# A change to a kernel

A Trainium2 kernel in Tile. Each change is traced through the code before it is run; then its result is given, and at the end why.

## The inputs

From the reference program:

~~~python
D_MODEL = 1024
BATCH = 1
SEQ = 512
DEPTH = 1
GRID_W = 64
N_HEADS = 8
HEAD_DIM = 64
ATTN_WIDTH = N_HEADS * HEAD_DIM
CONV_WIDTH = D_MODEL // 2
CONV_K = 3
WIN_ROWS_MAX = 8
WIN_COLS = 16
Q_COL_BLOCK = 16
KEY_COL_SPAN = 32
D_FF = 4 * D_MODEL
EPS = 1e-6
NEG_INF = -1e30
PROJ_SPLITS = [ATTN_WIDTH, ATTN_WIDTH, ATTN_WIDTH, CONV_WIDTH, CONV_WIDTH, CONV_WIDTH, D_MODEL]
PROJ_WIDTH = 3 * ATTN_WIDTH + 3 * CONV_WIDTH + 2 * D_MODEL
DEPTH_2 = 2
N_A_LAYERS = DEPTH_2 // 2
N_B_LAYERS = DEPTH_2 - N_A_LAYERS
D_FF_2 = 2816
RMS_EPS = 1e-6
RWKV_HEAD = 64
RWKV_HEADS = D_MODEL // RWKV_HEAD
DECAY_LORA = 64
AAA_LORA = 64
GATE_LORA = 128
GN_EPS = 64e-5
ATT_HEAD = 64
Q_HEADS = D_MODEL // ATT_HEAD
KV_HEADS = 4
GROUP = Q_HEADS // KV_HEADS
WINDOW = 128
BLOCK = 128
KV_WIDTH = KV_HEADS * ATT_HEAD
MASK_VALUE = -1e30
_drawn_inputs = setup_inputs
def setup_inputs(seed=0):
    out = dict(first_inputs(seed))
    for name, value in second_inputs(seed + 1).items():
        if name != "x":
            out[name + "_2"] = value
    return out
def setup_inputs(seed=0):
    import zlib
    import numpy as np
    out = dict(_drawn_inputs(seed))
    spreads = {}
    factors = {'q_norm_g': 8.0,
     'k_norm_g': 8.0,
     'rwkv_w1_2': 8.0,
     'rwkv_w2_2': 8.0,
     'rwkv_gn_b_2': 3.492,
     'attn_b_q_2': 8.0}
    for name, (base, spread) in spreads.items():
        noise = np.random.default_rng([zlib.crc32(name.encode()), seed]).standard_normal(out[name].shape)
        drawn = base * np.exp(spread * noise) if base else spread * noise
        out[name] = __import__('jax').numpy.asarray(drawn.astype(out[name].dtype))
    for name, factor in factors.items():
        out[name] = (out[name] * factor).astype(out[name].dtype)
    return out
~~~

## The kernel

This version passes the check below. Parts that the changes do not touch are left out, as marked.

~~~python
import bisect
import heapq
import math
from contextlib import ExitStack
import numpy as np
import concourse.bass as bass
import concourse.tile as tile
from concourse import mybir
from concourse._compat import with_exitstack
F32 = mybir.dt.float32
F32R = mybir.dt.float32r
I32 = mybir.dt.int32
AF = mybir.ActivationFunctionType
ALU = mybir.AluOpType
AX = mybir.AxisListType
PSUM = bass.MemoryType.PSUM
P = 128
T = 512
D = 1024
DC = D // P
NEG = -1e30
NA = 58
WARM = 6
KEEP = 3
SLACKS = {"gn_task": 6.0, "prep": 2.5, "scan_task": 2.0}
GROUPS = ((0, 7), (7, 15), (15, 22))
BANKS = {"m": 4, "t": 4}
URGENT = {"task": 1000, "gn_task": 1000, "run": 1000}
_VEC = {}
def _vec_layout():
    col = 0
    for name, n in [
        ("norm1_g", 8), ("norm2_g", 8), ("norm_g", 96), ("conv_w", 12), ("qk_g", 2), ("mu", 48),
        ("a0", 8), ("k_k", 8), ("k_a", 8), ("r_k", 8), ("gn_g", 8), ("gn_b", 8), ("kv_norm_g", 8),
        ("b_k", 2), ("b_q", 8), ("b_o", 8),
    ]:
        _VEC[name] = col
        col += n
    return col
NVEC = _vec_layout()
C_ID, C_ONES, C_BONES, C_UBLK, C_MA, C_SWA, C_SEL = 0, 128, 256, 384, 512, 640, 896
NCST = C_SEL + 1
R_BV, R_SINK = 0, 256
NROW = R_SINK + 16
class _Lane:
    def __init__(self):
        self.s, self.e = [], []
    def place(self, ready, dur):
        s, e = self.s, self.e
        i, t = bisect.bisect_right(e, ready), ready
        if i < len(s) and s[i] <= t:
            t, i = e[i], i + 1
        first, begin = i, t
        while i < len(s) and s[i] - t < dur:
            dur -= s[i] - t
            t, i = e[i], i + 1
        t += dur
        end = t
        if i > first or (first > 0 and e[first - 1] >= begin):
            if first > 0 and e[first - 1] >= begin:
                first -= 1
                begin = s[first]
            end = max(t, e[i - 1])
        s[first:i] = [begin]
        e[first:i] = [end]
        return t
class _Emit:
    SLACK = 1.1
    RINGS = {"wr": 3, "wh": 5, "wl": 5}
    def __init__(self):
        self.now, self.q, self.n, self.inside = 0.0, [], 0, False
        self.seq, self.begun = {}, set()
        self.last = self.hot = 0.0
        self.lanes = {k: _Lane() for k in ("act", "vt", "gp", "hw", "dma")}
        self.w, self.r, self.slot, self.ring, self.banks = {}, {}, {}, {}, {k: [] for k in BANKS}
# ... lines 76 to 81 stand in the diff
        name = ap.tensor.name
        width = ap.ap[0][0]
        if ap.space == bass.MemoryType.DRAM or width < 512:
            return [name]
        c0 = ap.offset % width
        c1 = c0 + sum((n - 1) * s for s, n in ap.ap[1:])
        return [(name, i) for i in range(c0 * 2 // width, c1 * 2 // width + 1)]
    def ready(self, aps):
        return max((self.w.get(k, 0.0) for ap in aps for k in self.keys(ap)), default=0.0)
    def avail(self, aps):
        return max((self.slot.get(ap.tensor.name, 0.0) if ap.space == PSUM else self.ready([ap]) for ap in aps), default=0.0)
    def new(self, ap, tag):
        name, t = ap.tensor.name, 0.0
        if tag in self.RINGS:
            ring = self.ring.setdefault(tag, [])
            if len(ring) >= self.RINGS[tag]:
                t = self.r.get(ring[-self.RINGS[tag]], 0.0)
            ring.append(name)
        elif tag in BANKS:
            banks = self.banks[tag]
            if len(banks) == BANKS[tag]:
                old = min(banks, key=lambda n: self.r.get(n, 1e9))
                t = self.r.get(old, 0.0)
                banks.remove(old)
            banks.append(name)
        elif tag == "a" and self.slots is not None and self.slots:
            t = heapq.heappop(self.slots)
        self.slot[name] = t
        for k in self.keys(ap):
            self.w[k] = t
    def free(self, tiles, n):
        if self.slots is not None:
            for t in [self.r.get(ap.tensor.name, 0.0) for ap in tiles] + [self.now] * n:
                heapq.heappush(self.slots, t)
    def gate(self, outs, t):
        return max([t] + [self.seq.get(ap.tensor.tag, 0.0) for ap in outs if self.is_new(ap)])
    @staticmethod
    def is_dram(ap):
        return ap.space == bass.MemoryType.DRAM
    def is_new(self, ap):
        return not self.is_dram(ap) and ap.tensor.name not in self.begun
    def begin(self, outs, t):
        for ap in outs:
            if self.is_new(ap):
                self.begun.add(ap.tensor.name)
                self.seq[ap.tensor.tag] = max(self.seq.get(ap.tensor.tag, 0.0), t)
    def done(self, outs, aps, t, lat):
        for ap in aps:
            n = ap.tensor.name
            self.r[n] = max(self.r.get(n, 0.0), t)
        for ap in outs:
            for k in self.keys(ap):
                self.w[k] = max(self.w.get(k, 0.0), t + lat) if self.is_dram(ap) else t + lat
    def op(self, eng, name, outs, ins):
        n = 1
        for d in (ins[0] if name == "tensor_reduce" else outs[0]).shape[1:]:
            n *= d
        small = sum(ap.shape[-1] == 1 for ap in ins[1:] if len(ap.shape) == 2)
        if eng == "act":
            dur = (0.05 if ins[0].space == PSUM else 0.094) + n / 1200.0 + 0.093 * small
        elif eng == "gp":
            dur = 0.14 + n * (0.0021 if name == "tensor_tensor" else 0.0002 if name == "memset" else 0.0035)
        else:
            fast = name == "memset" or (name in ("tensor_scalar", "tensor_copy") and ins[0].space != PSUM)
            dur = 0.07 + n / (1920.0 if fast else 960.0) + 0.06 * (small > 0)
        ready = self.gate(outs, self.ready(outs + ins))
        t = self.lanes[eng].place(ready, dur)
        if self.urgent:
            t = min(t, ready + dur + 0.2)
        self.begin(outs, t - dur)
        self.done(outs, outs + ins, t, 0.1)
    def dma(self, out, in_):
        n = 4
        for d in out.shape:
            n *= d
        t = self.lanes["hw"].place(self.gate([out], self.ready([in_] if self.is_dram(out) else [out, in_])), 0.46)
        self.begin([out], t - 0.46)
        t = self.lanes["dma"].place(t + 0.6, n / 340e3 + 0.05)
        self.done([out], [out, in_], t, 1.4)
    def tile_time(self, out, lhsT, dur):
        rows, cols = (ap.ap[0][1] for ap in (lhsT, out))
        shape = (64 if rows == 64 else 32 if rows <= 32 else 128, 64 if cols == 64 else 32 if cols <= 32 else 128)
        pos = (lhsT.offset // lhsT.ap[0][0], out.offset // out.ap[0][0])
        if shape != self.shape:
            dur += 0.09
        elif pos != self.pos:
            dur *= 0.5
        self.shape, self.pos = shape, pos
        return dur
    def pe(self, out, ins, dur):
        start = max(self.now, self.avail([out] + ins))
        if start > self.last + 2.0:
            self.hot = start
# ... lines 175 to 188 stand in the diff
            wait = next(gen)
        except StopIteration:
            handle["done"] = True
            return
        finally:
            self.urgent = 0
        if isinstance(wait, float):
# ... lines 196 to 207 stand in the diff
                self._one()
            elif t <= self.now:
                break
            elif self.step():
                pass
# ... lines 213 to 220 stand in the diff
        while not cond():
            if (self.q and self.q[0][0] <= self.now) or not self.step(not self.q):
                self._one()
        self.inside = False
    def step(self, force=False):
        if self.back is None or self.stepping:
            return False
        if self.want is not None:
            ok = self.want() if callable(self.want) else (force or self.avail(self.want) <= self.now)
            if not ok:
                return False
        self.stepping, inside, self.inside = True, self.inside, False
        try:
            self.want = next(self.back)
        except StopIteration:
            self.back = self.want = None
        finally:
            self.stepping, self.inside = False, inside
        return True
    def run(self, gen):
        for want in gen:
            if callable(want):
                self.until(want)
            else:
                self.need(*want)
class _Engine:
    def __init__(self, em, tc, eng, name):
        self.em, self.tc, self.eng, self.name = em, tc, eng, name
    def __getattr__(self, op):
        fn = getattr(self.eng, op)
        def call(*args, **kw):
            named = [("out" if i == 0 else "in", v) for i, v in enumerate(args)] + list(kw.items())
            aps = [(k, v) for k, v in named if isinstance(v, bass.AP)]
            outs = [v for k, v in aps if k in ("out", "accum_out")]
            ins = [v for k, v in aps if k not in ("out", "accum_out")]
            if op == "dma_start":
                self.em.dma(outs[0], ins[0])
            else:
                self.em.op(self.name, op, outs, ins)
            if not self.em.urgent or op == "dma_start":
                return fn(*args, **kw)
            with self.tc.high_priority(offset=self.em.urgent):
# ... lines 263 to 265 left out
def tile_net(ctx: ExitStack, tc: tile.TileContext, a: dict, out: bass.AP, dbg=None, stop=None):
    nc = tc.nc
    dbg = dbg or {}
    cpool = ctx.enter_context(tc.tile_pool(name="cpool", bufs=1))
    apool = ctx.enter_context(tc.tile_pool(name="apool", bufs=NA))
    wpool = ctx.enter_context(tc.tile_pool(name="wpool", bufs=5))
    spool = ctx.enter_context(tc.tile_pool(name="spool", bufs=24))
    hpool = ctx.enter_context(tc.tile_pool(name="hpool", bufs=8))
    psum = ctx.enter_context(tc.tile_pool(name="psum", bufs=1, space=PSUM))
    dram = ctx.enter_context(tc.tile_pool(name="dram", bufs=1, space=bass.MemoryType.DRAM))
    uid = [0]
    def nm(s):
        uid[0] += 1
        return f"{s}{uid[0]}"
    live, peak = [0], [0]
    def A(dt=F32):
        live[0] += 1
        peak[0] = max(peak[0], live[0])
        t_ = apool.tile([P, T], dt, tag="a", name=nm("a"))
        em.new(t_, "a")
        return t_
    def free(*tiles, n=0):
        live[0] -= len(tiles) + n
        em.free(tiles, n)
    def room(n):
        return live[0] + n <= NA - KEEP
    def S():
        return spool.tile([P, 64], F32, tag="s", name=nm("s"))
    def H():
        return HX()[:, 0:256]
    def HX():
        return hpool.tile([P, 260], F32, tag="h", name=nm("h"))
    def PS(side=None):
        tag = "t" if (em.inside if side is None else side) else "m"
        t_ = psum.tile([P, T], F32, tag=tag, name=nm(tag), bufs=BANKS[tag])
        em.new(t_, tag)
        return t_
    def dump(name, ap):
        if name in dbg:
            dma(out=dbg[name], in_=ap)
    em = _Emit()
    vt, gp, act = _Engine(em, tc, nc.vector, "vt"), _Engine(em, tc, nc.gpsimd, "gp"), _Engine(em, tc, nc.scalar, "act")
    dma = _Engine(em, tc, nc.sync, "sync").dma_start
    MUL, ADD, SUB, MAX = ALU.mult, ALU.add, ALU.subtract, ALU.max
    HALF = (slice(0, 256), slice(256, 512))
    FULL = slice(0, 512)
# ... lines 312 to 317 stand in the diff
    bones = cst[:, C_BONES : C_BONES + 128]
    ublk = cst[:, C_UBLK : C_UBLK + 128]
    mA = cst[:, C_MA : C_MA + 128]
    swam = cst[:, C_SWA : C_SWA + 256]
    def V(name, i=0):
        c = _VEC[name] + i
        return vec[:, c : c + 1]
    def mm(out_, lhsT, rhs, start=True, stop=True):
        nc.tensor.matmul(out_, lhsT=lhsT, rhs=rhs, start=start, stop=stop)
        n = 1
# ... lines 328 to 342 stand in the diff
        if scale is None:
            act.activation(out=out_, in_=in_, func=AF.Copy)
        else:
            act.activation(out=out_, in_=in_, func=AF.Copy, scale=scale)
    def wload(src, n, rows=P, eng=None):
        raw = wpool.tile([P, 1024], F32, tag="wr", name=nm("wr"), bufs=3)
        hi = wpool.tile([P, 1024], F32R, tag="wh", name=nm("wh"))
        lo = wpool.tile([P, 1024], F32R, tag="wl", name=nm("wl"))
        for t_, tag in ((raw, "wr"), (hi, "wh"), (lo, "wl")):
            em.new(t_, tag)
        dma(out=raw[:rows, :n], in_=src)
        copy(hi[:rows, :n], raw[:rows, :n])
        tt(eng or vt, lo[:rows, :n], raw[:rows, :n], hi[:rows, :n].bitcast(F32), SUB)
        return hi, lo
    def split_into(pair, src, cols=FULL, scale=None, eng=None):
        hi, lo = pair[0][:, cols], pair[1][:, cols]
        copy(hi, src, scale)
        if scale is None:
            tt(eng or vt, lo, src, hi.bitcast(F32), SUB)
        else:
            vt.scalar_tensor_tensor(out=lo, in0=src, scalar=scale, in1=hi.bitcast(F32), op0=MUL, op1=SUB)
    def pair():
        return A(F32R), A(F32R)
    def split(src, scale=None, eng=None):
        pr = pair()
        split_into(pr, src, FULL, scale, eng)
        return pr
    def gemm(ps, w, n, ks, xs, cols=FULL, first=None, last=None, eng=None):
        first, last = ks[0] if first is None else first, ks[1] - 1 if last is None else last
        hi, lo = wload(w[n, :, ks[0] * 128 : ks[1] * 128], (ks[1] - ks[0]) * 128, eng=eng)
        for k in range(*ks):
            sl = slice((k - ks[0]) * 128, (k - ks[0] + 1) * 128)
            em.need(ps[:, cols], hi[:, sl], lo[:, sl], xs[k][0][:, cols], xs[k][1][:, cols])
            mm3(ps[:, cols], hi[:, sl], lo[:, sl], xs[k][0][:, cols], xs[k][1][:, cols], k == first, k == last)
    def gemm_head(w, ns, xs, ready):
        pss = [PS() for _ in ns]
        ws = [wload(w[n], 1024) for n in ns]
        for hf in range(2):
            em.until(lambda: ready(hf))
            cols = HALF[hf]
            for k in range(DC):
                sl = slice(k * 128, (k + 1) * 128)
# ... lines 385 to 389 left out
        per = 1024 // ncol
# ... lines 391 to 402 left out
    def rsqrt_(y, v, tmp):
        vt.tensor_scalar(out=y.bitcast(I32), in0=v.bitcast(I32), scalar1=1, scalar2=None, op0=ALU.logical_shift_right)
        vt.tensor_scalar(out=y.bitcast(I32), in0=y.bitcast(I32), scalar1=-1.0, scalar2=float(0x5F3759DF), op0=MUL, op1=ADD)
        for _ in range(3):
# ... lines 407 to 409 left out
    class Stat:
# ... lines 411 to 415 left out
        def add(self, src, cols=FULL, eng=None):
            hs = [hf for hf in range(2) if cols in (FULL, HALF[hf])]
            if self.first[hs[0]]:
                act.activation(out=self.acc[:, cols], in_=src, func=AF.Square)
                for hf in hs:
                    self.first[hf] = False
            else:
                q = A()
                act.activation(out=q[:, cols], in_=src, func=AF.Square)
                tt(eng or gp, self.acc[:, cols], self.acc[:, cols], q[:, cols], ADD)
                free(q)
        def task(self, hf, bcast=True):
            b = slice(2 * hf, 2 * hf + 2)
            yield (self.acc[:, HALF[hf]],)
            ps = PS()
            for j in (2 * hf, 2 * hf + 1):
                mm(ps[:, j : j + 1], self.acc[:, j * 128 : (j + 1) * 128], onecol)
            y, v, t_ = self.s[:, 0:4][:, b], self.s[:, 4:8][:, b], self.s[:, 8:12][:, b]
            if self.pre is None:
                vt.tensor_scalar(out=v, in0=ps[:, b], scalar1=1.0 / D, scalar2=self.eps, op0=MUL, op1=ADD)
            else:
                pre = self.pre[:, b]
                vt.scalar_tensor_tensor(out=v, in0=ps[:, b], scalar=1.0 / D, in1=pre, op0=MUL, op1=MUL)
                tt(vt, v, v, pre, MUL)
                vt.tensor_scalar(out=v, in0=v, scalar1=self.eps, scalar2=None, op0=ADD)
            rsqrt_(y, v, t_)
            if self.pre is not None or self.post is not None:
                vt.scalar_tensor_tensor(out=y, in0=y, scalar=1.0 if self.post is None else self.post,
                                        in1=ones[:, 0:2] if self.pre is None else self.pre[:, b], op0=MUL, op1=MUL)
            if bcast:
                d = H()
                tt(vt, d.rearrange("p (j t) -> p j t", j=2), ident.unsqueeze(1).broadcast_to([P, 2, 128]),
                   y.unsqueeze(2).broadcast_to([P, 2, 128]), MUL)
                yield (d,)
                ps = PS()
                mm(ps[:, 0:256], ones, d)
                if self.rb is None:
                    self.rb = A()
                copy(self.rb[:, HALF[hf]], ps[:, 0:256])
            self.ready[hf] = True
        def all(self):
            return self.ready[0] and self.ready[1]
    def when(cond, fn):
        def g():
            while not cond():
                yield 0.25
            fn()
        return em.spawn(g())
    def attention(units, depth):
        state = {"next": 0, "busy": 0}
        def run(u):
            yield from u()
            state["busy"] -= 1
        while state["next"] < len(units) or state["busy"]:
            while state["busy"] < depth and state["next"] < len(units):
                em.spawn(run(units[state["next"]]))
                state["next"] += 1
                state["busy"] += 1
            yield 0.1
# ... lines 475 to 480 stand in the diff
    x, xs, wq = [], [], {}
    for c in range(DC):
        x.append(A())
        dma(out=x[c], in_=a["x"][:, c * T : (c + 1) * T])
        if c == 0:
            dma(out=vec, in_=a["vec"])
        for k, n in {0: ((0, 1), (1, 1)), 2: ((2, 2),), 4: ((4, 2),)}.get(c, ()):
            hi, lo = wload(a["w_qkv"][0][:, k * 512 : (k + n) * 512], n * 512)
            for i in range(n):
                wq[k + i] = (hi[:, i * 512 : (i + 1) * 512], lo[:, i * 512 : (i + 1) * 512])
        if c == 0:
            xs.append(split(x[0], V("norm1_g", 0)))
    dma(out=cst, in_=a["cst"])
    xs += [split(x[c], V("norm1_g", c)) for c in range(1, DC)]
    st = Stat()
    for c in range(DC):
        st.add(x[c], eng=vt if c % 2 else gp)
    for hf in range(2):
        em.spawn(st.task(hf))
    y1, y1s = st.y, []
    def squared():
        t_ = S()
        tt(vt, t_[:, 0:4], y1, y1, MUL)
        y1s.append(t_)
    when(st.all, squared)
    def qk_part(part, pss):
        raw, ss = [], S()
        for j in range(4):
            sq = A()
            act.activation(out=sq, in_=pss[j], func=AF.Square)
            r = A()
            vt.tensor_copy(r, pss[j])
            raw.append(r)
            vt.tensor_reduce(out=ss[:, 8 * j : 8 * j + 8], in_=sq.rearrange("p (h d) -> p h d", h=8), axis=AX.X, op=ADD)
        while not y1s:
            yield 0.25
        s2 = S()
        f, tmp, v = s2[:, 0:32], s2[:, 32:64], ss[:, 0:32]
        v3, f3 = (t_.rearrange("p (j h) -> p j h", j=4) for t_ in (v, f))
        tt(vt, v3, v3, y1s[0][:, 0:4].unsqueeze(2).broadcast_to([P, 4, 8]), MUL)
        vt.tensor_scalar(out=v, in0=v, scalar1=1.0 / 64, scalar2=1e-6, op0=MUL, op1=ADD)
        rsqrt_(f, v, tmp)
        vt.scalar_tensor_tensor(out=f3, in0=f3, scalar=0.125 if part == 0 else 1.0,
                                in1=y1.unsqueeze(2).broadcast_to([P, 4, 8]), op0=MUL, op1=MUL)
        for j in range(4):
            t3 = raw[j].rearrange("p (h d) -> p h d", h=8)
            tt(vt, t3, t3, f[:, 8 * j : 8 * j + 8].unsqueeze(2).broadcast_to([P, 8, 64]), MUL)
        for c in range(4):
            ps = PS()
            yield (ps, *raw)
            for j in range(4):
                transpose(ps[:, j * 128 : (j + 1) * 128], raw[j][:, c * 128 : (c + 1) * 128])
            t_ = A()
            copy(t_, ps, V("qk_g", part))
            qkT[part].append(t_)
    qkT = [[], []]
    hs = []
    for part in range(2):
        pss = [PS() for _ in range(4)]
# ... lines 540 to 542 left out
    pss = [PS() for _ in range(4)]
    gemm_n(pss, a["w_qkv"][2], xs)
    em.until(st.all)
    rb = st.rb
    vN = []
    for j in range(4):
        t_ = A()
        copy(t_, pss[j], y1[:, j : j + 1])
# ... lines 551 to 553 left out
        t_ = A()
# ... lines 555 to 557 left out
    em.until(lambda: all(h_["done"] for h_ in hs))
# ... lines 559 to 563 left out
    def na_unit(hp, j):
        HE = [(e, slice(64 * e, 64 * e + 64)) for e in range(2)]
        def unit():
# ... lines 567 to 573 left out
            for e, pr in HE:
                mm(pss[e][:, 0:256], qs[pr, :], ks[pr, :])
# ... lines 576 to 584 left out
            yield tuple(s2)
# ... lines 586 to 590 left out
            copy(pT, pt)
# ... lines 592 to 595 left out
            for kc in range(2):
                for e, pr in HE:
                    hd = 2 * hp + e
                    mm(po[pr, j * 128 : (j + 1) * 128], vg[G0[j] + 2 * kc][:, hd * 64 : hd * 64 + 64],
# ... lines 600 to 606 left out
    with tc.tile_pool(name="bpool", bufs=4) as bias_p:
# ... lines 608 to 610 left out
        for i in range(4):
# ... lines 612 to 620 left out
            copy(cv, z, w1)
# ... lines 622 to 633 left out
        em.until(lambda: att["done"])
# ... lines 635 to 654 left out
        t_ = A()
        tt(gp, natural(t_), rows_first(sg[0]), rows_first(sg[1]), ADD)
        mg.append(split(t_, eng=gp))
    h = []
    for c in range(DC):
        t_ = A()
        dma(out=t_, in_=a["x_nat"][:, c * T : (c + 1) * T])
        h.append(t_)
    class Entry:
        def __init__(self, gname=None, gidx=0):
            self.gname, self.gidx = gname, gidx
            self.xs = [pair() for _ in range(DC)] if gname else None
            self.st = Stat()
            self.n = [0, 0]
        def add(self, c, cols=FULL):
            if self.xs:
                split_into(self.xs[c], h[c][:, cols], cols, V(self.gname, self.gidx + c))
            self.st.add(h[c][:, cols], cols)
            for hf in range(2):
                if cols in (FULL, HALF[hf]):
                    self.n[hf] += 1
                    if self.n[hf] == DC:
                        em.spawn(self.st.task(hf))
# ... lines 678 to 680 left out
    for n in range(DC - 3):
# ... lines 682 to 684 left out
        en.add(n)
    ws = [wload(a["w_o"][n], 1024) for n in range(DC - 3, DC)]
    pss = [PS() for _ in ws]
    for hf in range(2):
        cols = HALF[hf]
        for n, ps, (hi, lo) in zip(range(DC - 3, DC), pss, ws):
# ... lines 691 to 694 left out
            en.add(n, cols)
# ... lines 696 to 700 left out
    def fetch_half(d, hf):
        hs = []
        for n in range(0, DC, 2):
            t_ = A()
            dma(out=t_.rearrange("p (c t) -> p c t", c=2), in_=d[n : n + 2, :, HALF[hf]].rearrange("c p t -> p c t"))
            hs += [t_[:, HW], t_[:, 256:512]]
        return hs
    class Half:
        def __init__(self, st, hf, gidx):
            self.st, self.hf, self.gidx, self.xs = st, hf, gidx, []
        def add(self, c, src):
            x_ = A(F32R)
            self.xs.append((x_[:, HW], x_[:, 256:512]))
            split_into(self.xs[c], src, HW, V("norm_g", self.gidx + c))
            self.st.add(src, HALF[self.hf])
            if self.full():
                em.spawn(self.st.task(self.hf))
        def full(self):
            return len(self.xs) == DC
    def ffn_half(layer, i, v, so, end):
        hf, st = v.hf, v.st
# ... lines 722 to 725 left out
        for gi, (lo_, hi_) in enumerate(groups):
            hid, ws = {}, []
            def hidden(j, ps):
                def fn():
                    live[0] -= 1
                    s_, x_ = H(), A(F32R)
                    tt(vt, s_, ps[:, HW], st.rb[:, HALF[hf]], MUL)
# ... lines 733 to 737 left out
            for j in range(lo_, hi_):
                yield lambda: all(w_["done"] for w_ in ws[:-1])
                ps = PS(False)
                for g in range(2):
                    hi, lo = wload(w_in[22 * g + j], 1024)
                    p_ = ps[:, HALF[g]]
# ... lines 744 to 752 left out
            for n in range(DC):
# ... lines 754 to 760 left out
                if gi == 0:
# ... lines 762 to 764 left out
                    o.append(tiles[-1][:, HALF[n % 2]])
                    copy(o[n], ps[:, HW])
                else:
                    tt(vt, o[n], ps[:, HW], o[n], ADD)
                if gi == 2:
                    so.add(o[n], HALF[hf], eng=vt)
# ... lines 771 to 774 left out
    def post_half(hf, o, hs, so, gidx, on_h):
        hs = hs()
        yield from so.task(hf)
        for c in range(DC):
            tt(gp if c % 4 == 3 else vt, o[c], o[c], so.rb[:, HALF[hf]], MUL)
# ... lines 780 to 785 left out
    for gi in range(4):
# ... lines 787 to 801 left out
        if gi == 0:
            em.until(en.st.all)
# ... lines 804 to 809 left out
        def mlp_out(n, ps, cols):
# ... lines 811 to 813 left out
            if gi == 3:
                for hf in range(2):
                    if cols in (FULL, HALF[hf]):
                        hv0[hf].add(n, h[n][:, HALF[hf]])
                        spill(hs0[n, :, HALF[hf]], h[n][:, HALF[hf]])
# ... lines 819 to 823 left out
        if gi == 3:
            ws = [wload(a["w_mlp_out"][n, :, ks[0] * 128 : ks[1] * 128], 1024) for n in range(nf, DC)]
            pss = [PS() for _ in ws]
            for hf in range(2):
                cols = HALF[hf]
# ... lines 829 to 833 left out
    def post_norm(hf, o, so, gidx, on_h):
        yield from so.task(hf)
        cols = HALF[hf]
        for c in range(DC):
            oc = o[c] if o[c].shape[1] == 256 else o[c][:, cols]
# ... lines 839 to 844 left out
    class Finish:
# ... lines 846 to 849 left out
        def turn(self):
            for j in range(4):
                while not self.en.full(j // 2):
                    yield 0.25
                for c in range(2):
# ... lines 855 to 859 left out
                    copy(self.h_t[j, c], ps)
        def group(self, lo_, hi_, hid, halves):
# ... lines 862 to 867 left out
            if hi_ == 22:
# ... lines 869 to 871 left out
                y, self.pre, self.small = self.en.st.y, S(), [S() for _ in range(4)]
# ... lines 873 to 880 left out
        def product(self, js, c, ks, x_of):
# ... lines 882 to 899 left out
            for j in js:
                for k in range(ends, ks[1]):
                    step(k, j)
                if ks[0] == 0:
                    self.o[j, c] = A()
                    copy(self.o[j, c], pss[j])
# ... lines 906 to 933 left out
    def ffn(layer, i, en, on_h=None):
        nonlocal h
        g0 = 48 * layer + (0 if i == 0 else 32)
        final = on_h is None
# ... lines 938 to 943 left out
        for lo_, hi_ in GROUPS:
            hid, waits = {}, []
            def hidden(j, pg, pu):
# ... lines 947 to 952 left out
                def fn():
# ... lines 954 to 959 left out
                    else:
                        for hf in range(2):
                            split_into(halves[hf][j], s_[:, HALF[hf]], slice(0, 256), eng=gp)
# ... lines 963 to 972 left out
            for j in js:
                if j >= 3:
                    em.until(lambda: all(w_["done"] for w_ in waits))
# ... lines 976 to 984 left out
            if lo_ == 0:
                for n in range(DC):
# ... lines 987 to 989 left out
                    copy(o[n], ps)
                continue
            for hf in range(1 if hi_ < 22 else 2):
                for n in range(DC):
# ... lines 994 to 996 left out
                    tt(vt, o[n][:, HALF[hf]], ps[:, 0:256], o[n][:, HALF[hf]], ADD)
                    if hi_ == 22:
                        so.add(o[n][:, HALF[hf]], HALF[hf], eng=vt)
# ... lines 1000 to 1002 left out
    def on_h3(c, cols):
        nonlocal en_kv
        if en_kv is None:
            en_kv = Entry("kv_norm_g")
        en_kv.add(c, cols)
# ... lines 1008 to 1012 left out
        t_ = A()
# ... lines 1014 to 1016 left out
        t_ = A()
# ... lines 1018 to 1020 left out
    def rwkv(on_h):
        nonlocal h
        live[0] = 8 + 8 + 2
        em.slots = [em.now] * (NA - live[0])
        st, so0, st_r = hv0[0].st, Stat(pre=hv0[0].st.y, post=0.5), Stat()
        hs_r = [None, None]
        def end0(hf):
            def post(o):
                def on_h(c, src):
                    st_r.add(src, HALF[hf])
# ... lines 1031 to 1035 left out
                while not room(4 - KEEP):
# ... lines 1037 to 1063 left out
        def norm_task(hf):
            cols = HALF[hf]
            while not st_r.ready[hf]:
# ... lines 1067 to 1070 left out
            for c in range(DC):
                while not room(1 - KEEP):
# ... lines 1073 to 1080 left out
                if hf == 0:
                    copy(d[:, 0:1], u[:, 0:1], -1.0)
# ... lines 1083 to 1091 left out
        def mix_task():
            for hf, i in MIXED:
                for c in range(DC):
                    while made[0] >= used[0] + AHEAD or (hf, c) not in ud or not room(MARGIN[0]):
# ... lines 1096 to 1099 left out
        for hf in range(2):
            em.spawn(norm_task(hf))
        em.spawn(mix_task())
        def take(hf, i, k):
            em.until(lambda: len(mixed[hf, i]) > k)
# ... lines 1105 to 1119 left out
        def lora_w(name, idx):
            ws = load_raw(a[name], 1024)
            ms = []
            for i, w_ in enumerate(ws):
                m_ = A()
                w4, m4 = (t_.rearrange("p (k i m) -> p k i m", k=4, i=len(idx)) for t_ in (w_, m_))
                for x, id_ in enumerate(idx):
                    c = _VEC["mu"] + 8 * id_ + 4 * i
                    mu = vec[:, c : c + 4].unsqueeze(2).broadcast_to([P, 4, 128 // len(idx)])
# ... lines 1129 to 1131 left out
        def lora1(hf, ws, ms):
            ps = PS()
            for k in range(DC):
                em.until(lambda: (hf, k) in ud)
                for i, t_ in enumerate((ws, ms)):
                    w_, x_ = t_[k // 4][:, (k % 4) * 128 : (k % 4 + 1) * 128], ud[hf, k][:, HALF[i]]
                    em.need(ps[:, HW], w_, x_)
                    mm(ps[:, HW], w_, x_, k == 0 and i == 0, k == DC - 1 and i == 1)
# ... lines 1140 to 1142 left out
        def keys(hf):
            st_ = kst[hf] = {"ss": None, "n": 0}
            def square(n, sq):
                yield (sq,)
                if st_["ss"] is None:
                    st_["ss"] = PS()
                for jj in range(2):
                    c = 16 * jj + 2 * n
                    mm(st_["ss"][:, c : c + 2], sq[:, jj * 128 : (jj + 1) * 128], bones[:, 0:128:64])
# ... lines 1152 to 1154 left out
            def norm(ps):
# ... lines 1156 to 1159 left out
                for n in range(0, DC, 2):
                    if n % 4 == 0:
                        fb = [A(), A()]
                        for jj in range(2):
                            c = 16 * jj + 2 * n
                            copy(fb[jj].rearrange("p (h d) -> p h d", d=64), f[:, c : c + 8].unsqueeze(2).broadcast_to([P, 8, 64]))
                    yield tuple(fb)
# ... lines 1167 to 1174 left out
                    for i in range(2):
                        kk = H()
                        vt.scalar_tensor_tensor(out=kk, in0=k_[:, HALF[i]], scalar=V("k_k", n + i), in1=pf[:, HALF[i]], op0=MUL, op1=MUL)
# ... lines 1178 to 1181 left out
            def fin(n, ps):
                if n % 2 == 0:
                    kt[hf, n // 2] = A()
                t_, sq = kt[hf, n // 2][:, HALF[n % 2]], H()
                copy(t_, ps[:, HW])
# ... lines 1187 to 1190 left out
        def values(hf):
            vs = []
            def turn(q, ts):
                for jj in range(2):
                    yield tuple(ts)
# ... lines 1196 to 1199 left out
                    copy(v_, ps)
# ... lines 1201 to 1204 left out
            def fin(n, ps):
                if n % 2 == 0:
                    vs.append(A())
                t_ = vs[-1][:, HALF[n % 2]]
                copy(t_, ps[:, HW])
# ... lines 1210 to 1213 left out
        def receptance(hf):
            def fin(n, ps):
                t_ = H()
                copy(t_, ps[:, HW])
# ... lines 1218 to 1221 left out
        def decay_task(hf, ps):
# ... lines 1223 to 1226 left out
            for q in range(2):
                w2 = A()
                dma(out=w2[0:65, :], in_=a["w2"][:, q * 512 : (q + 1) * 512])
                for jj in range(2):
                    p2 = PS()
                    yield (p2, mid, w2)
                    mm(p2, mid[0:65, jj * 128 : (jj + 1) * 128], w2[0:65, :])
# ... lines 1234 to 1237 left out
                    for c in range(4):
                        mm(pl[:, c * 128 : (c + 1) * 128], sig[:, c * 128 : (c + 1) * 128], ublk)
                    t_ = A()
                    copy(t_, pl)
# ... lines 1242 to 1246 left out
        def load_raw(src, n, rows=slice(0, P)):
            ts = [A() for _ in range(0, n, 512)]
# ... lines 1249 to 1251 left out
        def lora2(hf, w, rows, mid, done_):
            ws = load_raw(a[w], 1024, rows)
            for n in range(DC):
# ... lines 1255 to 1257 left out
                mm(p2[:, HW], w_, mid[rows, :])
                done_(n, p2)
            free(*ws)
        def a_task(hf, ps):
            x_ = A()
            mid = x_[:, HW]
            copy(mid[64:128, :], ps[64:128, HW])
# ... lines 1265 to 1271 left out
        def g_task(hf, ps):
# ... lines 1273 to 1275 left out
            def fin(n, p2):
                t_ = H()
                copy(t_, p2[:, HW])
# ... lines 1279 to 1292 left out
        def prep(q, j):
# ... lines 1294 to 1318 left out
            for c in range(2):
                bk, cg = A(), 2 * j + c
                b4 = bk.rearrange("p (q f) -> p q f", q=4)
                for e in range(2):
# ... lines 1323 to 1328 left out
                    copy(e4[pr, :, 0:1], tv(kk, pr, c, 0, 1))
# ... lines 1330 to 1335 left out
                for p in range(4):
                    for e in range(2):
                        pr = slice(64 * e, 64 * e + 64)
                        mm(pas[e][:, p * 128 : (p + 1) * 128], bk[pr, p * 128 : (p + 1) * 128], E[q, e, cg][pr, p * 128 : (p + 1) * 128])
                for e in range(2):
# ... lines 1341 to 1343 left out
                    copy(f4[pr, c], p4[pr, :, 0:64])
                    tt(vt, rb4[pr, c], p4[pr, :, 64:128], mA[pr, 64:128].unsqueeze(1).broadcast_to([64, 4, 64]), MUL)
                    tt(vt, ee.rearrange("p (q f) -> p q f", q=4)[qr], p4[qr], mA[qr].unsqueeze(1).broadcast_to([64, 4, 128]), MUL)
# ... lines 1347 to 1350 left out
                copy(BKN[q, cg], pn)
# ... lines 1352 to 1368 left out
        def bonus(q, j, rk):
            while not flags.get(("v", j // 2, q)):
# ... lines 1371 to 1375 left out
            mm(pbn, bones, rk)
# ... lines 1377 to 1379 left out
        def inverse(j):
# ... lines 1381 to 1389 left out
            for i in range(31):
# ... lines 1391 to 1395 left out
                tt(gp, o, X4[:, 0:r, i : i + 1].broadcast_to(sh), A4[:, i : i + 1, i + 1 : 32].broadcast_to(sh), MUL)
# ... lines 1397 to 1412 left out
            for q in range(2):
# ... lines 1414 to 1417 left out
                for u, e, cs in UE:
                    mm(pt[RA[e], cs], t8[RA[e], u, 0:32], ident[RA[e], RA[e]])
                t11 = H()
                for e in range(2):
                    copy(t11[RA[e], :], pt[RA[e], 0:256])
                pg = PS()
                yield (pg, t11)
                for u, e, cs in UE:
                    mm(pg[RB[e], cs], f[RA[e], u * 64 + 32 : u * 64 + 64], t11[RA[e], cs])
                g_ = H()
                for e in range(2):
                    copy(g_[RB[e], :], pg[RB[e], 0:256])
                pw = PS()
                yield (pw, g_)
                for u, e, cs in UE:
                    mm(pw[RA[e], cs], g_[RB[e], cs], t8[RB[e], u, 32:64])
                for e in range(2):
                    copy(t8[RA[e], :, 32:64], pw[RA[e], 0:256].rearrange("p (u i) -> p u i", u=8))
# ... lines 1436 to 1438 left out
        def prep_task():
            for n in range(8):
                j, q = n // 2, n % 2
                hf = j // 2
                while not all(flags.get(n_) for n_ in (("k", hf, q), ("lg", hf), ("a", hf), ("r", hf, q))):
                    yield 0.3
                while n >= prepped[0] + 2 or not room(12):
# ... lines 1446 to 1449 left out
        def gn_task(q, j, py):
            while ("g", j // 2) not in flags:
# ... lines 1452 to 1455 left out
            for e in range(2):
                copy(y4[:, :, e, :], py[e].rearrange("p (q d) -> p q d", q=4))
# ... lines 1458 to 1462 left out
            tt(vt, y3, y3, mean.unsqueeze(2).broadcast_to([P, 8, 64]), SUB)
# ... lines 1464 to 1468 left out
            tt(vt, y3, y3, f.unsqueeze(2).broadcast_to([P, 8, 64]), MUL)
# ... lines 1470 to 1481 left out
            for pp in range(2):
# ... lines 1483 to 1487 left out
                copy(hi, src)
# ... lines 1489 to 1492 left out
        def scan_task(q):
# ... lines 1494 to 1499 left out
            for c in range(8):
                j, par = c // 2, c % 2
                while (q, j) not in TT or not flags.get(("v", j // 2, q)):
# ... lines 1503 to 1515 left out
                for p in range(4):
                    for e in range(2):
                        mm(pr_[64 * e : 64 * e + 64, p * 64 : p * 64 + 64], ee[e][:, p * 128 : p * 128 + 64], sv4[:, p, e, :])
                rr = H()
                copy(rr, pr_[:, 0:256])
                pu = PS()
                yield (pu, rr, TT[q, j])
                for p in range(4):
                    for e in range(2):
                        hr = slice(64 * e, 64 * e + 64)
                        mm(pu[hr, p * 64 : p * 64 + 64], TT[q, j][hr, (par * 4 + p) * 64 : (par * 4 + p + 1) * 64],
                           rr[hr, p * 64 : p * 64 + 64])
                for e in range(2):
                    hr = slice(64 * e, 64 * e + 64)
                    if e:
                        copy(uv4[hr, :, e, :], pu[hr, 0:256].rearrange("p (q d) -> p q d", q=4))
# ... lines 1532 to 1538 left out
                if c < 7:
                    psn = PS()
                    for p in range(4):
                        for e in range(2):
                            mm(psn[64 * e : 64 * e + 64, p * 64 : p * 64 + 64], bkn[:, p * 128 + 64 * e : p * 128 + 64 * e + 64],
                               uv4[:, p, e, :])
                    stt = H()
                    if snat is None:
                        copy(stt, psn[:, 0:256])
# ... lines 1548 to 1552 left out
                    for e in range(2):
                        hr = slice(64 * e, 64 * e + 64)
                        tt(vt, sn4[hr, :, e, :], st3[hr], pc3[hr].broadcast_to([64, 4, 64]), MUL)
                    free(bkn)
                    snat = H()
                    tt(gp, snat.rearrange("p (q d) -> p q d", q=4), st3, pc3.broadcast_to([P, 4, 64]), MUL)
                def yo(e, p):
                    return py[e][par * 64 : par * 64 + 64, p * 64 : p * 64 + 64]
                for p in range(4):
                    for e in range(2):
                        mm(yo(e, p), ee[e][:, p * 128 + 64 : p * 128 + 128], sv4[:, p, e, :], p == 0, False)
                for p in range(4):
                    for e in range(2):
                        hr = slice(64 * e, 64 * e + 64)
                        mm(yo(e, p), ARB[q, j][hr, (par * 4 + p) * 64 : (par * 4 + p + 1) * 64], uv4[hr, p, e, :], False, p == 3)
# ... lines 1568 to 1577 left out
        def post(hf, o, hs, so):
            yield from so.task(hf)
            for c in range(DC):
                tt(gp if c % 4 == 3 else vt, o[c], o[c], so.rb[:, HALF[hf]], MUL)
                vt.scalar_tensor_tensor(out=hs[c], in0=o[c], scalar=V("norm_g", 24 + c), in1=hs[c], op0=MUL, op1=ADD)
                dma(out=hs1[c, :, HALF[hf]], in_=hs[c])
                hv[hf].add(c, hs[c])
# ... lines 1585 to 1587 left out
        def w_o(hf):
# ... lines 1589 to 1594 left out
            xz = [tuple(t_[:, (k % 2) * 256 : (k % 2 + 1) * 256] for t_ in zq[hf, k // 2]) for k in range(DC)]
            o, hs = [], fetch_half(hsp, hf)
            for n in range(DC):
# ... lines 1598 to 1605 left out
                o.append(t_[:, HALF[n % 2]])
                copy(o[n], ps[:, HW])
                so.add(o[n], HALF[hf], eng=vt)
            free(*(zq[hf, k][i] for k in range(4) for i in range(2)))
            em.spawn(post(hf, o, hs, so))
        def end1(hf):
            def post_(o):
                while "last" not in flags:
                    yield 0.25
                def hs():
                    for n in range(DC):
                        dma(out=h[n][:, HALF[hf]], in_=hs1[n, :, HALF[hf]])
                    return [h[n][:, HALF[hf]] for n in range(DC)]
                yield from post_half(hf, o, hs, hv[3], 40, lambda c, src: on_h(c, HALF[hf]))
# ... lines 1620 to 1626 left out
        em.back = background()
        em.step()
        lw = {}
        for hf, i in ORDER:
# ... lines 1631 to 1648 left out
        em.until(lambda: min(done["z"]) >= 3 and len(hv) > 0)
        em.run(w_o(1))
        em.until(lambda: hv[1].full())
        em.until(lambda: em.back is None)
        em.slots = None
        h = [A() for _ in range(DC)]
        flags["last"] = True
        em.run(ffn_half(0, 1, hv[1], hv[3], end1(1)))
    with tc.tile_pool(name="ipool", bufs=1) as ipool:
        rwkv(on_h3)
    if stop == "rwkv":
        em.until(lambda: not em.q)
        return
    kvpool = ctx.enter_context(tc.tile_pool(name="kvpool", bufs=1))
    em.until(lambda: en_kv is not None and en_kv.full(0))
# ... lines 1664 to 1672 left out
    vss = [PS(True) for _ in range(4)]
    gemm_n(vss, a["w_kv"], en_kv.xs, ncol=256)
    em.until(en_kv.st.all)
    kd, vsh = [], []
    for n in range(2):
        t_ = A()
        tt(vt, t_, pss[n], en_kv.st.rb, MUL)
        act.activation(out=t_, in_=t_, func=AF.Identity, bias=V("b_k", n))
        for e in range(2):
# ... lines 1682 to 1684 left out
            kd.append(tuple(kvpool.tile([P, T], F32R, name=nm("kd")) for _ in range(2)))
            split_into(kd[-1], d)
    for j in range(4):
        t_ = kvpool.tile([P, 256], F32, name=nm("vsh"))
# ... lines 1689 to 1692 left out
    def on_h4(c, cols):
        nonlocal en_a
        if en_a is None:
            en_a = Entry("norm_g", 48 + 16)
        en_a.add(c, cols)
    ffn(1, 0, en, on_h4)
    em.until(lambda: en_a is not None and en_a.full(0))
# ... lines 1700 to 1704 left out
    zs = [pair() for _ in range(DC)]
    HP = (slice(0, 64), slice(64, 128))
    def q_out(n, ps):
        def fn():
# ... lines 1709 to 1712 left out
            for e in range(2):
                hi = qts[n][e][HP[e], :]
                copy(hi, t_[HP[e], :])
# ... lines 1716 to 1720 left out
    def sw_unit(n, j):
        g = n // 2
        k0, nk, m0 = (0, 128, 128) if j == 0 else ((j - 1) * 128, 256, 0)
        def unit():
            while not q_ready[n]:
# ... lines 1726 to 1730 left out
            for e in range(2):
                for i in range(2):
                    mm(ps[:, e * 256 : e * 256 + nk], qs[e], ks[i], i == 0, i == 1)
# ... lines 1734 to 1742 left out
            yield tuple(s2)
# ... lines 1744 to 1749 left out
            copy(pT[:, 0 : 2 * nk], pt[:, 0 : 2 * nk])
# ... lines 1751 to 1755 left out
            for kc in range(nc_):
                for e in range(2):
                    i = e * nc_ + kc
                    mm(po[HP[e], jj * 128 : (jj + 1) * 128], vsh[k0 // 128 + kc][:, g * 64 : g * 64 + 64],
# ... lines 1760 to 1762 left out
            if so_t[n, hf][1] == 2:
                split_into(zs[n], po[:, 0:256], HALF[hf])
# ... lines 1765 to 1767 left out
    em.until(lambda: all(w_["done"] for w_ in ws))
# ... lines 1769 to 1773 left out
    em.until(lambda: att0["done"])
    att1 = em.spawn(attention([sw_unit(n, j) for n in range(DC) for j in range(2, 4)], 3))
    o = [A() for _ in range(DC)]
    so = Stat()
    en = Entry("norm_g", 48 + 32)
    for hf in range(2):
        if hf == 1:
            em.until(lambda: att1["done"])
        cols = HALF[hf]
        for n in range(DC):
# ... lines 1784 to 1786 left out
            so.add(o[n][:, cols], cols, eng=vt)
        em.spawn(post_norm(hf, o, so, 48 + 24, en.add))
    ffn(1, 1, en)
    em.until(lambda: not em.q)
def _consts():
    c = np.zeros((P, NCST), np.float32)
# ... lines 1793 to 1819 left out
def _wt(w):
    k, n = w.shape
    return np.ascontiguousarray(w.reshape(k // 128, 128, n // 128, 128).transpose(2, 1, 0, 3).reshape(n // 128, 128, k))
def _wn(w, ncol=512):
    k, n = w.shape
# ... lines 1825 to 1827 left out
def pack(inp):
# ... lines 1829 to 1834 left out
    def put(name, arr):
        c = _cols(arr)
        vec[:, _VEC[name] : _VEC[name] + c.shape[1]] = c
# ... lines 1838 to 1854 left out
    w["cst"] = _consts()
    w["row"] = np.ascontiguousarray(np.broadcast_to(
        np.concatenate([g["b_kv_2"][256:], g["attn_sinks_2"][0]])[None], (P, NROW)))
    w["last_g"] = np.ascontiguousarray(np.broadcast_to(g["norm_g_2"].reshape(-1, D)[-1:], (P, D)))
# ... lines 1859 to 1888 left out
def kernel(**inputs):
# ... lines 1890 to 1894 left out
    arrays, aps = {}, {}
    for name, arr in packed.items():
        arrays[f"in_{name}_dram"] = arr
        aps[name] = nc.dram_tensor(f"in_{name}_dram", arr.shape, F32, kind="ExternalInput").ap()
    out = nc.dram_tensor("out_0_dram", (P, DC * T), F32, kind="ExternalOutput").ap()
    with _tile.TileContext(nc) as tc:
        tile_net(tc, aps, out)
    r = _run(nc, [arrays], core_ids=[0])
    return unpack(r.results[0]["out_0_dram"])
~~~

## The check

Each version is built for the chip and then run in the instruction-level simulator with its race detector on. The run must end, and the outputs must be finite and agree with the reference within bounds. A version can fail by a data race, a semaphore race, a deadlock, NaN or inf, wrong values, a read of memory that it has not written, or a refusal by the build. The simulator fills memory that was never written with NaN and refuses most reads of bytes that still belong to an earlier tile. Tile gives a tile its slot at its first write; tiles of one tag take their slots in the order in which the code first writes them, while other ready work may be reordered; a deadlock over slots is found when the kernel is built.

## Change 1, to the kernel above

~~~diff
--- before.py
+++ after.py
@@ -76,6 +76,7 @@
         self.slots = None
         self.urgent = 0
         self.shape, self.pos = (128, 128), (0, 0)
+        self.filler, self.bank, self.opened = None, None, set()
         self.back, self.want, self.stepping = None, None, False
     @staticmethod
     def keys(ap):
@@ -175,14 +176,22 @@
         if start < self.hot + 3.0:
             dur *= 2
         self.now = self.last = start + dur
+        self.opened.add((out.tensor.name, out.offset))
         self.done([out], ins, self.now, 0.25)
+    def fill(self, ap, until):
+        ap = ap if ap is not None else self.bank
+        if self.filler is None or ap is None:
+            return
+        while until - self.now > 0.25 and self.slot.get(ap.tensor.name, 0.0) <= self.now:
+            self.filler(ap, (ap.tensor.name, ap.offset) not in self.opened)
     def spawn(self, gen):
         handle = {"done": False}
         self.n += 1
-        heapq.heappush(self.q, (self.now, self.n, gen, handle))
+        heapq.heappush(self.q, (self.now, self.n, gen, handle, None))
         return handle
     def _one(self):
-        due, _, gen, handle = heapq.heappop(self.q)
+        due, _, gen, handle, bank = heapq.heappop(self.q)
+        self.fill(bank, due)
         self.now = max(self.now, due)
         self.urgent = URGENT.get(gen.__name__, 0)
         try:
@@ -196,12 +205,16 @@
             due = self.now + wait
         else:
             due = max(self.now, self.avail(wait) + (SLACKS.get(gen.__name__, self.SLACK) if isinstance(wait, tuple) else 0.0))
+        bank = None
+        if isinstance(wait, tuple):
+            bank = next((ap for ap in wait if ap.space == PSUM and len(ap.shape) == 2), None)
         self.n += 1
-        heapq.heappush(self.q, (due, self.n, gen, handle))
+        heapq.heappush(self.q, (due, self.n, gen, handle, bank))
     def need(self, *aps):
         if self.inside:
             return
         self.inside = True
+        self.bank = aps[0] if aps[0].space == PSUM else None
         while True:
             t = self.avail(aps)
             if self.q and self.q[0][0] <= self.now:
@@ -213,8 +226,9 @@
             elif self.q and self.q[0][0] <= t:
                 self._one()
             else:
+                self.fill(None, t)
                 break
-        self.inside = False
+        self.inside, self.bank = False, None
     def until(self, cond):
         assert not self.inside
         self.inside = True
@@ -312,6 +326,7 @@
     cst = cpool.tile([P, NCST], F32, name="cst")
     vec = cpool.tile([P, NVEC], F32, name="vec")
     row = cpool.tile([P, NROW], F32, name="row")
+    zeros = cpool.tile([P, 512], F32R, name="zeros")
     ident = cst[:, C_ID : C_ID + 128]
     ones = cst[:, C_ONES : C_ONES + 128]
     onecol = cst[:, C_ONES : C_ONES + 1]
@@ -328,15 +343,18 @@
         for d in rhs.shape[1:]:
             n *= d
         m = lhsT.shape[-1]
-        dur = 0.0025 + (max(n, 2 * m if m > 64 else m) if rhs.dtype == F32R else n * 4) / 2400.0
+        dur = 0.0134 * (1 if rhs.dtype == F32R else 2) + (max(n, 2 * m if m > 64 else m) if rhs.dtype == F32R else n * 4) / 2400.0
         em.pe(out_, [lhsT, rhs], em.tile_time(out_, lhsT, dur))
+    def zero_product(out_, start):
+        n = out_.shape[-1]
+        mm(out_, zeros[:, 0 : out_.shape[0]], zeros[:, 0:n], start, False)
     def mm3(ps, sh, sl, mh, ml, start, stop):
         mm(ps, sh, mh, start, False)
         mm(ps, sh, ml, False, False)
         mm(ps, sl, mh, False, stop)
     def transpose(out_, in_):
         nc.tensor.transpose(out_, in_, ident[: in_.shape[0], : in_.shape[0]])
-        em.pe(out_, [in_], em.tile_time(out_, in_, 0.11))
+        em.pe(out_, [in_], em.tile_time(out_, in_, 0.22))
     def tt(eng, out_, in0, in1, op):
         eng.tensor_tensor(out=out_, in0=in0, in1=in1, op=op)
     def copy(out_, in_, scale=None):
@@ -475,6 +493,9 @@
     t_ = H()
     gp.memset(t_, 0.0)
     copy(t_[:, 0:1], t_[:, 0:1])
+    for hf in range(2):
+        copy(zeros[:, HALF[hf]], t_)
+    em.filler = zero_product
     ps = PS()
     for _ in range(WARM):
         mm(ps[:, 0:256], t_[:, 0:128], t_)
~~~

### Trace

1. The diff in order.
- `_Emit.__init__`: new fields `filler`, `bank`, `opened`, all Python state.
- `pe` records `(name, offset)`. `fill` issues extra products into a PSUM AP until a modelled time. `spawn`, `_one` and the re-push carry a fifth tuple item, `bank`.
- `need` sets `self.bank` to `aps[0]` when that is PSUM, fills before leaving, and clears the field.
- `cpool` gains `zeros`, [128, 512] F32R, 2048 bytes per partition.
- `mm` and `transpose` get other modelled durations, which move the emission order.
- `zero_product` is a matmul of `zeros` with `zeros`, `stop` False.
- The start-up writes `zeros` in two halves and sets `em.filler`.

2. Heap tuples: are both pushes and the pop consistent? `spawn` pushes five items ending in None, `_one` unpacks five, and the re-push writes five. `self.n` is unique, so comparison never reaches the generators. Closed by `due, _, gen, handle, bank = heapq.heappop(self.q)`.

3. Who writes `zeros` before its first read? `gp.memset(t_, 0.0)` covers all 256 columns of `t_`. The two copies write columns 0:256 and 256:512 of `zeros`, all 128 partitions. `em.filler` is set after both; until then `fill` returns at `if self.filler is None`. Each copy is a ScalarE activation into F32R, the same form as `copy(hi[...], raw[...])` in `wload`. Every byte is written, with a zero.

4. Operands of the product: for `out_` of [128, 512], lhsT is `zeros[:, 0:128]` and rhs `zeros[:, 0:512]`, so K = 128, M = 128, N = 512, which is one bank of fp32. For an output of 64 partitions, M = 64. Both operands start at partition 0 in SBUF and the output is PSUM. These are legal.

5. Does `fill` end? Each filler passes through `em.pe`, which sets `self.now = start + dur`. For N = 512, dur is about 0.0134 + 0.213 us, so `until - self.now` falls on each trip. A tile whose modelled slot is 1e9 never enters, because `slot <= now` is false. The loop ends for finite `until`.

6. Can a filler spoil an accumulation? Take `gemm` with `ps[:, cols]`.
- First k: the pair `(name, offset)` is not in `opened`, so the filler has start True and writes zeros. The real product with `k == first` starts again and overwrites.
- Middle k: the pair is in `opened`, so start is False. The bits of those columns are set by the real products, and zero is added.
- Second half, offset 256: its first filler clears the bits of the bank, but not the data (the Trainium skill's PSUM page). Half 0 has ended by then and only its readers remain.

In `lora1` the same `ps[:, HW]` is filled between k steps and its columns keep their bits. In `ffn_half`, `p_ = ps[:, HALF[g]]` runs g = 0 before g = 1. These printed cases hold.

7. A sharper case: a PSUM tile shared by several units, such as `po` in `na_unit`, written at `po[pr, j * 128 : ...]`. Were a unit to yield whole `po`, then after units 0 and 1 the second unit's start would have cleared the bits of columns 0:128, and a start-False filler would overwrite unit 0's result with zeros. Whether the yield names `po` stands in lines 592 to 595, and in 1751 to 1755 for `sw_unit`, which are left out. That remains possible and not shown.

8. Does opening tiles early deadlock slots of tag "t"? `fill` demands the modelled slot be free, and `em.new` counts a bank from `PS()` on, so a filled tile already held a modelled bank. Tiles written with no yield between, such as `psn = PS()`, skip that test only when the model is already at 1e9. No printed trip reaches it.

9. Space: does the extra 2048 bytes fit? Per partition, with the pools that stay open (`ctx.enter_context`):
- `apool`: 58 × 512 × 4 = 118784.
- `wpool`: raw 3 × 4096 = 12288; hi 5 × 4096 = 20480; lo 20480; together 53248.
- `spool`: 24 × 256 = 6144.
- `hpool`: 8 × 260 × 4 = 8320.
- `cpool` before: NCST = 897, 3588 bytes; NVEC = 8+8+96+12+2+48+8+8+8+8+8+8+8+2+8+8 = 248, 992 bytes; NROW = 272, 1088 bytes; together 5668.

The sum before is 192164.

`kvpool` is entered on `ctx` after `ipool` has closed, with everything above still open. `kd` takes, for n in 2 and e in 2, two tiles of [128, 512] F32R: 8 × 2048 = 16384. `vsh` takes 4 × 1024 = 4096. Each has its own name and all must live through the attention, with `bufs=1`. That is 20480.

Total before: 212644. Total after: 214692.

10. The limit: the SBUF page of the Trainium skill gives 224 KiB active on trn2 less 16 KiB of DMA descriptor scratch, about 208 KiB = 212992 bytes. Before the change 348 bytes remained. Rounding tiles to 32 bytes adds 16 × 8 = 128 for the 1040-byte tiles and 28 for `cst`, leaving 192, so the passing version still fits. After the change the excess is 214692 − 212992 = 1700 bytes, 1856 with rounding. Could something shrink elsewhere? The diff leaves `NA = 58`, `WIN`-free pool counts, `bufs=5`, `bufs=24` and `bufs=8` unchanged, so nothing pays for `zeros`. Further `kvpool` tiles in left-out lines would only enlarge the excess, and the 348 bytes leave room for almost none.

11. Correction to step 10: "`WIN`-free pool counts" means nothing; the counts that matter are `NA`, the `wpool` bufs, `spool` and `hpool`, none of which the diff touches. The page says "about" 208 KiB, so a slightly larger real limit is the one doubt. A passing total 348 bytes below the stated figure makes that figure likely exact.

12. Weighing: the shared `po` hazard is possible but rests on unseen lines, and would appear only at run time. The space excess is met while the pools are laid out, on every schedule, when `kvpool` is placed beside `cpool` with its new 2048 bytes. The forecast is that the build refuses the kernel for lack of SBUF space.

Verdict before the run: the build refuses it (chance of passing: 12 in 100).

### Result

The version was refused by the build.

~~~text
ValueError: Not enough space for pool "kvpool" with 20 kb per partition, max_allocated=0 in MemoryType.SB. There was 18.03125 kb per partition left
  Pool allocated at kernel.py:1683
  line 1922, in kernel: tile_net(tc, aps, out)
~~~

## Trying a fix

Steps 9 and 10 found it: `kvpool` needs 20 kb and 18.03125 kb remain, so 2016 bytes are missing. The 2048 bytes of `zeros` set it off. Repair: keep 128 zero columns, 512 bytes, and pay for them with two 256-byte `spool` slots.

~~~diff
--- before.py
+++ after.py
@@ -284,5 +284,5 @@
     apool = ctx.enter_context(tc.tile_pool(name="apool", bufs=NA))
     wpool = ctx.enter_context(tc.tile_pool(name="wpool", bufs=5))
-    spool = ctx.enter_context(tc.tile_pool(name="spool", bufs=24))
+    spool = ctx.enter_context(tc.tile_pool(name="spool", bufs=22))
     hpool = ctx.enter_context(tc.tile_pool(name="hpool", bufs=8))
     psum = ctx.enter_context(tc.tile_pool(name="psum", bufs=1, space=PSUM))
@@ -327,5 +327,5 @@
     vec = cpool.tile([P, NVEC], F32, name="vec")
     row = cpool.tile([P, NROW], F32, name="row")
-    zeros = cpool.tile([P, 512], F32R, name="zeros")
+    zeros = cpool.tile([P, 128], F32R, name="zeros")
     ident = cst[:, C_ID : C_ID + 128]
     ones = cst[:, C_ONES : C_ONES + 128]
@@ -347,6 +347,6 @@
         em.pe(out_, [lhsT, rhs], em.tile_time(out_, lhsT, dur))
     def zero_product(out_, start):
-        n = out_.shape[-1]
-        mm(out_, zeros[:, 0 : out_.shape[0]], zeros[:, 0:n], start, False)
+        n = min(out_.shape[-1], 128)
+        mm(out_[:, 0:n], zeros[:, 0 : out_.shape[0]], zeros[:, 0:n], start, False)
     def mm3(ps, sh, sl, mh, ml, start, stop):
         mm(ps, sh, mh, start, False)
@@ -494,6 +494,5 @@
     gp.memset(t_, 0.0)
     copy(t_[:, 0:1], t_[:, 0:1])
-    for hf in range(2):
-        copy(zeros[:, HALF[hf]], t_)
+    copy(zeros, t_[:, 0:128])
     em.filler = zero_product
     ps = PS()
~~~

The smaller `zeros` returns 1536 bytes and `spool` returns 512, so 20.03125 kb should remain for the 20 kb of `kvpool`. The fillers still run, on at most 128 columns, at an unchanged offset. Two risks remain: 22 `S` slots may be too few somewhere in left-out lines, which would show as a deadlock over slots, and a filler may zero a shared tile such as `po`, a fault that the refusal would have hidden. Chance of passing: 55 in 100.

The patched version stopped with an error in the simulator.

~~~text
RuntimeError: I-12988: start=True matmul into m1667_9872 clears the has_written bits of its PSUM bank on partitions 0-127 while an accumulation group is still open there (no stop=True yet): that group's next start=False matmul would overwrite its partial sums instead of accumulating
~~~

### A second try, on top of the first

The space fault is gone; the run now shows a fault that the refusal hid. Matmul I-12988 starts in the bank of `m1667_9872` while a group there has no stop. `zero_product` passes stop False always, so a filler before a group leaves one open. `opened` is never cleared either: a filler after a group's stop, with its pair still in the set, still goes out with start False and stop False. A filler at an unseen offset, such as a whole `ps` or a second half, starts while another group may be open. The message does not tell which of these met here. This repair goes by a tile's group state: in an untouched tile a filler starts and stops by itself, inside the last open group it only adds, and elsewhere it stays out. `fill` is the one place common to all fillers, and this also guards the shared `po` of step 7.

~~~diff
--- before.py
+++ after.py
@@ -77,5 +77,5 @@
         self.urgent = 0
         self.shape, self.pos = (128, 128), (0, 0)
-        self.filler, self.bank, self.opened = None, None, set()
+        self.filler, self.bank, self.opened = None, None, {}
         self.back, self.want, self.stepping = None, None, False
     @staticmethod
@@ -177,5 +177,5 @@
             dur *= 2
         self.now = self.last = start + dur
-        self.opened.add((out.tensor.name, out.offset))
+        self.opened[out.tensor.name] = None
         self.done([out], ins, self.now, 0.25)
     def fill(self, ap, until):
@@ -183,6 +183,12 @@
         if self.filler is None or ap is None:
             return
-        while until - self.now > 0.25 and self.slot.get(ap.tensor.name, 0.0) <= self.now:
-            self.filler(ap, (ap.tensor.name, ap.offset) not in self.opened)
+        name, key = ap.tensor.name, (ap.offset, tuple(ap.shape))
+        while until - self.now > 0.25 and self.slot.get(name, 0.0) <= self.now and self.opened.get(name, key) == key:
+            start = name not in self.opened
+            self.filler(ap, start)
+            if start:
+                del self.opened[name]
+            else:
+                self.opened[name] = key
     def spawn(self, gen):
         handle = {"done": False}
@@ -346,7 +352,9 @@
         dur = 0.0134 * (1 if rhs.dtype == F32R else 2) + (max(n, 2 * m if m > 64 else m) if rhs.dtype == F32R else n * 4) / 2400.0
         em.pe(out_, [lhsT, rhs], em.tile_time(out_, lhsT, dur))
+        if not stop:
+            em.opened[out_.tensor.name] = (out_.offset, tuple(out_.shape))
     def zero_product(out_, start):
         n = min(out_.shape[-1], 128)
-        mm(out_[:, 0:n], zeros[:, 0 : out_.shape[0]], zeros[:, 0:n], start, False)
+        mm(out_[:, 0:n], zeros[:, 0 : out_.shape[0]], zeros[:, 0:n], start, start)
     def mm3(ps, sh, sl, mh, ml, start, stop):
         mm(ps, sh, mh, start, False)
~~~

A filler now starts only in a tile that no real product has touched, and it stops in the same instruction. Otherwise it adds zero inside the group that is open at its own offset and shape, or is not issued. No filler should then open a group or clear another's bits. Space stays as it was. Fewer fillers change the modelled times and so the emission order, so a slot deadlock or an order fault in left-out lines remains possible. Chance of passing: 72 in 100.

The patched version passed the check.

The run confirms that the space suffices, and it shows no open-group fault; the patched version was not run on a chip. It cures both faults for the check. It gives up two `spool` slots, zero columns past 128, and fills in closed tiles or in groups of another shape. That 22 slots suffice was a guess at left-out lines. `t = self.r.get(old, 0.0)` still makes an unread bank look free to `fill`.

## Why change 1 failed

The rule of the first fault is per-partition capacity: a pool entered on `ctx` stays allocated, so `zeros` in `cpool` was still held when `kvpool` was placed. Before the change 32 spare bytes alone protected that placement.

The first run of a built program showed a second fault. A start=True product clears the has_written bits of its whole bank on the quadrants that it writes, as the Trainium skill's PSUM page states, and for the products of this kernel the simulator refuses it while a group there is still open. The fillers chose start by name and offset alone and never stopped. Before the change no product was issued outside the kernel's own groups. The printed lines do not show which group was open. If it was a filler's own group, holding only zeros and no later product relying on its bits, a chip would have lost nothing there, and the patch only quiets the check at that place; if it was a group of the kernel with sums still to add, those sums would have been lost. The run after the fillers' starts and stops were bound to a tile's group state had no such fault.

On a chip. The build refuses this version, so no program exists and nothing reaches a chip.

The trace in hindsight. Steps 9 and 10 decided the first result. Step 10's "348 bytes remained" and "leaving 192" are false: the message gives 18464 + 2048 − 20480 = 32. Its excess "1700 bytes, 1856 with rounding" is 2016. Step 11's "makes that figure likely exact" rests on the false 348 and is not shown: the builder had 160 bytes less than the trace's rounded total implies, and the printed lines do not show where they go.

Step 1 noted "`stop` False", but step 6 followed only the bits and not whether a filler's group ends, which the second run turned on. Step 7 rested on left-out lines and stays open for the failing version; the patched version adds to an opened tile only where offset and shape match its last open group.

Steps 5 and 8 speak of a modelled slot at 1e9, which the code never sets: 1e9 is only the default in the key of `min(banks, ...)`. A tile that takes over a bank not yet read gets the slot 0.0. This is not shown to have decided a result.

To carry over. When a change adds an SBUF tile to a pool that stays open, add up, for each pool entered later, all the pools open at that point, in bytes and with padding, because a late pool such as `kvpool` may have had only a few bytes spare. When it also adds products to PSUM tiles of others, follow the start and the stop of each through the whole bank.
